# A change to a kernel

A Trainium2 kernel in raw Bass. Each change is traced through the code before it is run; then its result is given, and at the end why.

## The inputs

From the reference program:

~~~python
D_MODEL = 1024
BATCH = 1
SEQ = 256
DEPTH = 2
GRID_W = 64
CTX_LEN = 256
EPS = 1e-6
F_FLOOR = 1e-20
N_MOD = 6
HG_WIDTH = 512
HG_HEADS = 4
HG_DIM = HG_WIDTH // HG_HEADS
CHUNK = 16
SC_WIDTH = 512
SC_HALF = SC_WIDTH // 2
CONV_W = 3
IN_COLS = 5 * HG_WIDTH + 3 * SC_WIDTH
SPLITS = tuple(HG_WIDTH * i for i in range(1, 6)) + (5 * HG_WIDTH + SC_WIDTH, 5 * HG_WIDTH + 2 * SC_WIDTH)
PEER_HEADS = 8
PEER_QDIM = 256
PEER_HALF = PEER_QDIM // 2
N_KEYS = 128
N_EXPERTS = N_KEYS * N_KEYS
PEER_TOPK = 16
PEER_BLOCK = 128
N_MIXERS = 3
N_LAYERS_A = (DEPTH + 2) // N_MIXERS
N_LAYERS_B = (DEPTH + 1) // N_MIXERS
N_LAYERS_C = DEPTH // N_MIXERS
HEAD_DIM = 64
N_HEADS = D_MODEL // (2 * HEAD_DIM)
V_HEAD_DIM = 2 * HEAD_DIM
Q_BLOCK = 128
ROPE_THETA = 10000.0
D_FF = 4 * D_MODEL
HYENA_EMB_DIM = 33
HYENA_FILTER_ORDER = 64
HYENA_SHORT_WIDTH = 3
HYENA_DECAY_TARGET = 1e-2
HYENA_FAST_DECAY_PCT = 0.3
HYENA_SLOW_DECAY_PCT = 1.5
CONV_WIDTH = 31
NORM_EPS = 1e-6
LN_EPS = 1e-5
def setup_inputs(seed=0):
    out = dict(first_inputs(seed))
    for name, value in second_inputs(seed + 1).items():
        if name != "x":
            out[name + "_2"] = value
    return out
def setup_inputs(seed=0):
    import zlib
    import numpy as np
    out = dict(_drawn_inputs(seed))
    spreads = {}
    factors = {'ctx': 15.378,
     'c_ctx': 6.63,
     'norm_mlp_post_2': 2.872,
     'attn_lambda_2': 8.0,
     'attn_subln_2': 21.499,
     'hy_b_in_2': 4.31,
     'hy_b_short_2': 5.367,
     'hy_filt_freq_2': 3.697,
     'hy_b_out_2': 64.0,
     'norm_mix_pre_2': 2.779,
     'norm_mix_post_2': 2.839}
    for name, (base, spread) in spreads.items():
        noise = np.random.default_rng([zlib.crc32(name.encode()), seed]).standard_normal(out[name].shape)
        drawn = base * np.exp(spread * noise) if base else spread * noise
        out[name] = jnp.asarray(drawn.astype(out[name].dtype))
    for name, factor in factors.items():
        out[name] = (out[name] * factor).astype(out[name].dtype)
    return out
~~~

## The kernel

This version passes the check below. Parts that the changes do not touch are left out, as marked.

~~~python
from contextlib import ExitStack
import itertools
import numpy as np
import concourse.bass as bass
from concourse import mybir
from concourse.alu_op_type import AluOpType as ALU
ACT = mybir.ActivationFunctionType
AX = mybir.AxisListType.X
F32 = mybir.dt.float32
F32R = mybir.dt.float32r
U32 = mybir.dt.uint32
U8 = mybir.dt.uint8
P = 128
# ... lines 14 to 22 left out
PH, PK, TOPK = 8, 128, 16
NSEL = PH * TOPK
NEXP = PK * PK
# ... lines 26 to 46 left out
        self.split, self.m0 = split, m0
        self.count = count
def program(nc, A, out):
    ctx = ExitStack()
    place_of = {}
    def sb(name, shape, dt=F32):
        place_of[name] = -(-nc.sbuf_base // 32) * 32
        return ctx.enter_context(nc.sbuf_tensor(name, shape, dt))
    def rounded(name, shape, where, skip=0):
        return nc.alloc_sbuf_tensor_at(name, shape, F32R, offset=place_of[where] + 4 * skip)
    def sem(name):
        return ctx.enter_context(nc.semaphore(name))
    with ctx:
        ring = sb("ring", [P, 2, KT, CW])
        xs = sb("xs", [P, NT, D])
        cs = sb("cs", [P, NT, D])
        hA, hB = sb("hA", [P, NT, D]), sb("hB", [P, NT, D])
        hT = sb("hT", [P, KT, T])
        vec = sb("vec", [P, 3, D])
        GAIN, SCALE, SHIFT = range(3)
        GATE = SCALE
        pgate = sb("pgate", [P, D])
        mod_io = sb("mod_io", [P, 2, CW])
        ident = sb("ident", [P, P])
        mean_mat = sb("mean_mat", [P, P])
        masks = sb("masks", [P, 14, P], U8)
        iota16 = sb("iota16", [P, TOPK])
        states = sb("states", [P, 2, HEADS, P])
        lb = sb("lb", [P, 2, 2, HEADS])
        oml = sb("oml", [P, 2, 2, HEADS])
        convc = sb("convc", [P, 2, HEADS, 3])
        condS = sb("condS", [P, KT, 4])
        stat = sb("stat", [P, 16])
        eps = sb("eps", [P, 1])
        ARENA = 27776
        arena = sb("arena", [P, ARENA])
        W_HI = 2 * (FF // P) * T + NT * D
        hT_hi, hT_lo = rounded("hT_hi", [P, KT, T], "hT"), rounded("hT_lo", [P, KT, T], "hB")
        w_lo = rounded("w_lo", [P, 2, KT, CW], "ring")
        w_hi = rounded("w_hi", [P, 2, KT, CW], "arena", W_HI)
        hid_hi = rounded("hid_hi", [P, FF // P, T], "arena")
# ... lines 88 to 94 stand in the diff
                self.at = 0
            def take(self, *dims):
                n = int(np.prod(dims))
                flat = arena[:, self.at:self.at + n]
                self.at += n
                assert self.at <= ARENA, self.at
                if len(dims) == 1:
                    return flat
                names = "abcd"[:len(dims)]
                return flat.rearrange(f"p ({' '.join(names)}) -> p {' '.join(names)}",
                                      **{k: v for k, v in zip(names, dims)})
        ring_full = [sem(f"ring_full{s}") for s in range(2)]
        QUARTERS = 4
        part_full = [[sem(f"part_full{s}{q}") for q in range(QUARTERS)] for s in range(2)]
        high_done = sem("high_done")
        low_done = sem("low_done")
        tr_low = sem("tr_low")
        sq_done = sem("sq_done")
        hid_high = sem("hid_high")
        ring_done = sem("ring_done")
        bank_free = sem("bank_free")
        first_in = sem("first_in")
        consts_in = sem("consts_in")
        cond_ready = sem("cond_ready")
        bias_in = [sem(f"bias_in{s}") for s in range(2)]
        mod_stored = [sem(f"mod_stored{s}") for s in range(2)]
        masks_in = sem("masks_in")
        vec_full = sem("vec_full")
        vec_used = sem("vec_used")
        normed = sem("normed")
        tr_done = sem("tr_done")
        tr_out = sem("tr_out")
        lev_ready = sem("lev_ready")
        lev_mm = sem("lev_mm")
        scan_ready = sem("scan_ready")
        o_done = sem("o_done")
        o_sq = sem("o_sq")
        o_ms = sem("o_ms")
        o_root = sem("o_root")
        kr_turned = sem("kr_turned")
        kr_out = sem("kr_out")
# ... lines 136 to 142 left out
        gate_sub = sem("gate_sub")
        gate_exp = sem("gate_exp")
        picks = sem("picks")
# ... lines 146 to 156 left out
        held_out = sem("held_out")
        held_in = sem("held_in")
# ... lines 159 to 194 left out
        dve_step, act_step, pool_step = sem("dve_step"), sem("act_step"), sem("pool_step")
# ... lines 196 to 250 left out
        def mod(l, who, j):
            return mods[l, who, j * D:(j + 1) * D]
        def pre(l, who, g, j):
            return [(GAIN, g), (SHIFT, mod(l, who, j)), (SCALE, mod(l, who, j + 1))]
        X, C = 0, 1
        rows = {}
        rows["n_c0"] = pre(0, C, A["norm1_g"][0], 0)
        rows["r_c0"] = [(GATE, mod(0, C, 2))]
        rows["p_c0"] = pre(0, C, A["norm2_g"][0], 3)
        rows["n_x0"] = pre(0, X, A["norm1_g"][0], 0)
        rows["r_x0"] = [(GATE, mod(0, X, 2))]
        rows["p_x0"] = pre(0, X, A["norm2_g"][0], 3)
        rows["n_x1"] = pre(1, X, A["norm1_g"][1], 0)
        rows["n_c1"] = pre(1, C, A["norm1_g"][1], 0)
        rows["r_x1"] = [(GATE, mod(1, X, 2))]
        rows["p_x1"] = pre(1, X, A["norm2_g"][1], 3)
        rows["n_kv"] = pre(2, C, A["norm_mix_pre"][0], 0)
        rows["final"] = [(GAIN, A["final_g"])]
        rows["n_q"] = pre(2, X, A["norm_mix_pre"][0], 0)
        rows["o_0"] = [(GAIN, A["norm_mix_post"][0]), (GATE, mod(2, X, 2))]
        rows["n_m0"] = pre(2, X, A["norm_mlp_pre"][0], 3)
        rows["m_0"] = [(GAIN, A["norm_mlp_post"][0]), (GATE, mod(2, X, 5))]
        rows["n_h"] = pre(3, X, A["norm_mix_pre"][1], 0)
        rows["o_1"] = [(GAIN, A["norm_mix_post"][1]), (GATE, mod(3, X, 2)), (SHIFT, A["hy_b_out"])]
        rows["n_m1"] = pre(3, X, A["norm_mlp_pre"][1], 3)
        rows["m_1"] = [(GAIN, A["norm_mlp_post"][1]), (GATE, mod(3, X, 5))]
        stage_no, rows_in, total = {}, {}, 0
        for j, (name, rs) in enumerate(rows.items()):
            stage_no[name] = j
            total += 16 * len(rs)
            rows_in[name] = total
        norm_order = [s for s in rows if s[0] in "np" and s != "final"]
        norm_buf = {s: hB if s in ("n_x0", "p_x0", "n_x1", "n_kv") else hA for s in norm_order}
        norm_no = {s: j for j, s in enumerate(norm_order)}
        turn_no = {s: j for j, s in enumerate(
            ["n_c0", "p_c0", "n_x0", "p_x0", "n_x1", "n_c1", "p_x1", "n_kv", "kc", "n_q", "q", "kx", "ao",
             "n_m0", "n_h", "vv", "n_m1"])}
        parts_of = {"n_c0": L_in[0], "n_c1": L_in[2], "n_q": L_qkv,
                    "n_m0": L_up[0], "n_h": L_hin, "n_m1": L_up[1]}
        low_no = {s: j for j, s in enumerate(parts_of)}
        resid_no = {s: j for j, s in enumerate(
# ... lines 292 to 298 stand in the diff
        SELS = [(w, t, n, j) for j, (w, t, lo, hi) in enumerate(SEGS) for n in range(lo, hi)]
        SEG_END = list(itertools.accumulate(hi - lo for _, _, lo, hi in SEGS))
        PAIRS = [n // 2 for n in SEG_END]
        FIRST_PAIRS, ALL_PAIRS = PAIRS[4], PAIRS[6]
        def on_pe(j):
# ... lines 304 to 321 stand in the diff
            PICK_SLOTS[k] = [FIRST_PAIRS + 13 + 5 * j + i for i in range(5)]
        class Times:
            def __init__(self, norm, turn, base):
                self.norm, self.turn = norm, turn
                r = base + 4
                self.chunk = [[base, base, base + 1, base + 1], [base + 2, base + 2, base + 3, base + 3],
                              [r, r, r + 1, r + 1], [r + 1, r + 2, r + 2, r + 3]]
                self.chunk += [[r + 4 + 4 * c + b for b in range(4)] for c in range(4)]
                self.evict = [c[-1] + 1 for c in self.chunk]
# ... lines 331 to 343 stand in the diff
        SF, KF, SB, KB, Q, QF, QB, G, CG, BG = [a.take(HEADS, T) for _ in range(10)]
        HV = Q
        OSQ, ORS = SF, SB
        att = a.take(NT, HEADS, T)
        ivN = a.take(NT, HW)
        mixT = hT
        KRN = arena[:, 8 * 1024:10 * 1024].rearrange("p (d s h k) -> p d s h k", d=2, s=NT, h=HEADS)
        assert a.at <= MAIN
        a = Area()
        qrT = a.take(2 * PH, T)
        subk = a.take(2 * PH, PK)
        sc = a.take(2 * PH, PK)
        sc2 = [sc, qrT.rearrange("p j t -> p (j t)")[:, 0:2 * PH * PK].rearrange("p (j k) -> p j k", k=PK)]
        eqs2 = [b.rearrange("p j k -> p (j k)").rearrange("p (n a) -> p n a", a=TOPK) for b in sc2]
        cand = a.take(PH, TOPK, TOPK)
        vals = a.take(PH, 2, TOPK)
        vidx = a.take(PH, 2, TOPK).bitcast(U32)
        vidx_f = a.take(PH, 2, TOPK)
        top = a.take(PH, TOPK)
        pos = a.take(PH, TOPK).bitcast(U32)
        pos2 = a.take(2, NSEL).bitcast(U32)
        pos_f = a.take(2, NSEL)
        sel = a.take(2, NSEL)
        eidx_f = a.take(NSEL)
        zsum = a.take(PH)
        assert a.at <= MAIN
        a = Area()
        a.at = MAIN
        gates = a.take(2, NT, NSEL)
        eidx = a.take(2, NT, NSEL).bitcast(U32)
        uv = a.take(SLOTS, 2 * D)
        assert a.at >= W_HI + 2 * KT * CW
        ivN1 = uv[:, 0, 0:NT * HW].rearrange("p (t v) -> p t v", t=NT)
        assert MAIN + 2 * 2 * NT * NSEL // 2 + NT * HW <= W_HI
        acc = a.take(D)
        dots = a.take(4)
        coef = a.take(4)
        a = Area()
        kcN = a.take(NT, D)
        vN = a.take(2 * NT, D)
        kT = a.take(AH, 2 * T)
        assert a.at <= MAIN
# ... lines 386 to 394 left out
        assert a.at <= W_HI
        a.at = W_HI
# ... lines 397 to 401 left out
        a.at = 2 * (FF // P) * T
# ... lines 403 to 409 left out
        assert a.at >= 2 * (FF // P) * T
        idft = a.take(2, NT, T)
        assert a.at <= W_HI
        a.at = W_HI
        Vf = a.take(2, NT, D)
        vNat = a.take(NT, D)
        a.at = W_HI + 2 * KT * CW
# ... lines 417 to 426 left out
        f_spec = arena[:, a.at:a.at + 4 * D].rearrange("p (c d) -> p c d", c=2)
# ... lines 428 to 431 left out
        assert a.at <= MAIN
# ... lines 433 to 466 left out
        def weave(first, last, segment, *streams):
            due = [next(x, None) for x in streams]
            for g in range(first, last + 1):
                segment(g, first, last)
                for n, x in enumerate(streams):
                    while due[n] is not None and due[n] <= g:
                        due[n] = next(x, None)
            assert due == [None] * len(streams), due
# ... lines 475 to 478 left out
        def _(sp):
# ... lines 480 to 544 left out
            sp.wait_ge(picks, pick_no[0, 1, 3] + 1)
# ... lines 546 to 577 left out
        def _(pe):
# ... lines 579 to 684 left out
            def modulation(l):
                L = L_mod[l]
                for c in range(L.n):
                    o = ps[0:2, 2 * ((L.e0 + c) % 2), :]
                    for half in range(2):
                        yield MOD_AT[l] + 2 * c + half
# ... lines 691 to 713 left out
            def make_states(k, iv):
                for d, src in enumerate((KF, KB)):
# ... lines 716 to 781 left out
            def front_pieces(m):
                L, times, n = L_in[m], TIMES[m], {1: 1, 3: 2}[m]
# ... lines 784 to 800 left out
            def level_pieces(m):
                times, base = TIMES[m], {1: 9, 3: 25}[m]
# ... lines 803 to 833 left out
            def back_pieces(m):
                at = TIMES[m].tail
                yield at
                pe.wait_ge(scan_ready, 2)
                attend(m, range(2))
                yield at + 1
                attend(m, range(2, HEADS)).then_inc(o_done, 1)
                yield at + 3
                pe.wait_ge(bank_free, L_in[m].e0 + 7 + 3)
                mean_square(1, 2 * ((L_in[m].e0 + 7) % 2))
                yield OUT
                pe.wait_ge(mix_ready, 2)
                yield from out_pieces(L_out[m], OUT)
# ... lines 847 to 865 left out
            def peer_pieces(p, first):
                for c in range(first, 4):
                    for b in range(4):
                        yield WQ[p][c][b]
                        query(p, c, b)
                        if b == 2 and c > first:
                            yield WQ[p][c - 1][3] + 2
                            score(p, c - 1)
                yield WQ[p][3][3] + 2
                score(p, 3)
                yield WQ[p][3][3] + 3
                pe.wait_ge(score_out, 8 * p + 8)
# ... lines 878 to 892 left out
            def segment(g, first, last):
# ... lines 894 to 957 left out
            def filters():
                yield FILTERS + 1
                pe.wait_ge(filt_in, 16 * N_FILTER_TABS)
                for j in range(3):
                    if j:
                        yield FILTERS + 1 + 3 * j
# ... lines 964 to 967 left out
                for t in range(NT):
                    yield FILTERS + 10 + t
# ... lines 970 to 977 left out
                for part in range(2):
                    for ft in range(NT):
                        yield FILTERS + 14 + 2 * part + ft
# ... lines 981 to 990 left out
                yield FILTERS + 18
                pe.wait_ge(k_out, 2)
            def early_mods():
                yield 6
                modulation0(10, 11)
                yield 7
                modulation0(11, 12)
# ... lines 998 to 1004 left out
            weave(0, FIRST_PAIRS, segment,
                  itertools.chain(peer_pieces(0, 1), early_mods(), turn_norm_pieces("n_x0", TIMES[1].turn), front_pieces(1)),
                  level_pieces(1),
                  itertools.chain(back_pieces(1), turn_norm_pieces("p_x0", POST + 3), peer_pieces(1, 0),
                                  modulation(1), modulation(2), filters(),
                                  turn_norm_pieces("n_x1", TIMES[3].turn), front_pieces(3)), level_pieces(3))
# ... lines 1011 to 1033 left out
            weave(FIRST_PAIRS, ALL_PAIRS, segment,
                  itertools.chain(peer_pieces(2, 1), modulation(3), turn_norm_pieces("n_kv", KV + 3), kv_pieces()))
# ... lines 1036 to 1076 left out
        def _(act):
# ... lines 1078 to 1146 left out
            def modulation(l):
                for c in range(12):
                    yield MOD_AT[l] + 2 * c + 2
# ... lines 1150 to 1161 left out
                act.activation(s.rearrange("p h t -> p (h t)"), pair(L.e0 + c), ACT.Sigmoid)
                act.activation(k.rearrange("p h t -> p (h t)"), pair(L.e0 + c), ACT.Sigmoid,
                               scale=-1.0).then_inc(bank_free, 1)
                after(L, c)
            def take_chunk(L, c):
                if c == 2:
                    copy_features(L, 2, Q)
                elif c == 3:
                    copy_tokens(L, 3, ivN)
                else:
                    dst, func = {4: (CG, ACT.Copy), 5: (HV, ACT.Copy), 6: (BG, ACT.Copy), 7: (G, ACT.Silu)}[c]
                    copy_features(L, c, dst, func)
                after(L, c)
            def square_out(n):
                act.wait_ge(o_done, n + 1)
                act.activation(OSQ.rearrange("p h t -> p (h t)"), ps[:, 4:6, :].rearrange("p a b -> p (a b)"),
                               ACT.Square).then_inc(o_sq, 1)
            def root_out(n, bank):
                act.wait_ge(o_ms, n + 1)
                act.activation(ORS.rearrange("p h t -> p (h t)"), ps[:, bank:bank + 2, :].rearrange("p a b -> p (a b)"),
                               ACT.Sqrt, bias=eps[:, 0:1]).then_inc(o_root, 1)
            def take_states(k):
                act.wait_ge(kr_turned, k + 1)
                act.activation(KRN.rearrange("p d s h k -> p (d s) (h k)"), ps[:, 4:8, :], ACT.Copy).then_inc(kr_out, 1)
                act.wait_ge(st_done, k + 1)
                act.activation(states[:, :, :, :].rearrange("p d h v -> p d (h v)"), ps[:, 4:6, :],
                               ACT.Copy).then_inc(st_out, 1)
            def mixer0():
                L = L_in[0]
                for c in range(2):
                    forget(L, c)
                for c in range(2, 8):
                    take_chunk(L, c)
                modulation0(8, 9)
                square_out(0)
                root_out(0, 6)
                modulation0(9, 10)
                take_states(0)
            def front_pieces(m):
                L, times = L_in[m], TIMES[m]
# ... lines 1202 to 1208 stand in the diff
                    yield times.evict[c]
                    if c < 2:
                        forget(L, c)
                    else:
                        take_chunk(L, c)
            def back_pieces(m):
                at = TIMES[m].tail
                yield at + 2
                square_out(1)
                yield at + 4
                root_out(1, 2 * ((L_in[m].e0 + 7) % 2))
            def query_out(p, c):
                copy_features(L_wq[p], c, qrT[:, 4 * c:4 * c + 4, :])
            def take_score(p, c):
                for t in range(NT):
                    act.wait_ge(score_mm, 8 * p + 2 * c + t + 1)
                    act.activation(sc2[t][:, 4 * c:4 * c + 4, :].rearrange("p j k -> p (j k)"), ps[:, 4 + t, :],
                                   ACT.Copy).then_inc(score_out, 1)
            def peer_pieces(p, first):
                for c in range(first, 4):
                    yield WQ[p][c][3] + 1
                    if c > first:
                        take_score(p, c - 1)
                    query_out(p, c)
                yield WQ[p][3][3] + 3
# ... lines 1234 to 1240 stand in the diff
            def pick_exp(k):
                h = slice(k[2] * HQ, (k[2] + 1) * HQ)
                act.wait_ge(gate_sub, pick_no[k] + 1)
                act.activation(top[:, h, :], top[:, h, :], ACT.Exp).then_inc(gate_exp, 1)
            def pick_pieces(keys):
                for k in keys:
# ... lines 1247 to 1255 stand in the diff
                    act.wait_ge(dot_done, 2 * (g + 1))
                    act.activation(coef[:, c], dots[:, c], ACT.Gelu).then_inc(gelu_done, 1)
            def kv_pieces():
                for c, dst in enumerate((kcN[:, :, 0:CW], kcN[:, :, CW:D], vN[:, 0:NT, 0:CW], vN[:, 0:NT, CW:D])):
                    yield KV + 5 + 4 * c + 4
                    if c == 0:
                        act.wait_ge(picks, len(PICK_ORDER))
                    copy_tokens(L_kv, c, dst)
                yield from turn_pieces("kc", kT[:, :, 0:T], KV + 23)
            def filter_pieces():
                for j in range(3):
                    yield FILTERS + 1 + 3 * j
                    if j == 0:
                        act.wait_ge(f_arg, 1)
                    act.wait_ge(f_mm, j + 1)
                    act.activation(f_x[0:ORDER, :], ps[0:ORDER, 0, 0:T], ACT.Identity, scale=f_b[0:ORDER, 3:4],
                                   bias=f_b[0:ORDER, 4 + j:5 + j]).then_inc(f_lin, 1)
                    yield FILTERS + 3 + 3 * j
                    act.wait_ge(f_red, j + 1)
                    act.activation(f_hid[0:ORDER, :], f_x[0:ORDER, :], ACT.Sin).then_inc(f_sin, 1)
                for part in range(2):
                    yield FILTERS + 15 + 2 * part
                    act.wait_ge(k_mm, part + 1)
                    act.activation(f_spec[:, part], ps[:, 0:4, :].rearrange("p a b -> p (a b)"), ACT.Copy).then_inc(k_out, 1)
                    act.wait_ge(k_out, part + 1)
                    act.dma_start(spectra[part].rearrange("(t p) d -> p t d", p=P),
                                  f_spec[:, part].rearrange("p (t d) -> p t d", t=NT)).then_inc(spec_out, 16)
            def attention():
                for j in range(NT * AH):
                    b, par = 4 + 2 * (j % 2), j % 2
                    act.wait_ge(s_bias, j + 1)
                    if j >= 2:
                        act.wait_ge(a_turned, j - 1)
                    for half in range(2):
                        act.activation(prob[:, par, half, :], ps[:, b + half, :], ACT.Exp, scale=AD ** -0.5,
                                       bias=a_small[:, par, half:half + 1],
                                       accum_out=a_small[:, par, 2 + half:3 + half]).then_inc(s_exp, 1)
                    if j >= 1:
                        attention_out(j - 1)
                attention_out(NT * AH - 1)
# ... lines 1296 to 1305 left out
                               accum_out=ao_ms[:, j:j + 1]).then_inc(ao_sq, 1)
            def mlp(i):
                stream = [(L, c) for L in (L_up[i], L_down[i]) for c in range(8)]
                turn_norm(f"n_m{i}")
                L = L_up[i]
                for c in range(8):
                    n = 8 * i + c
                    sq = hid_sq[:, c % 2, :]
                    chunk_there(L, c)
                    if c >= 2:
                        act.wait_ge(hid, n - 1)
                    act.activation(sq, pair(L.e0 + c), ACT.Relu).then_inc(bank_free, 1)
                    act.wait_ge(bank_free, L.e0 + c + 3)
                    act.activation(sq, sq, ACT.Square).then_inc(sq_done, 1)
                    act.wait_ge(sq_done, n + 1)
                    act.activation(hid_hi[:, 4 * c:4 * c + 4, :].rearrange("p b t -> p (b t)"), sq, ACT.Copy).then_inc(hid_high, 1)
                    split_high(*stream[c + 2])
                L = L_down[i]
                for c in range(2, 8):
                    split_high(L, c)
                    if c in (5, 7):
                        b = 0 if c == 5 else 1
                        act.wait_ge(ring_done, L.g0 + 4 * b + 3 + 3)
                        e = L.e0 + b
                        act.activation(yM[:, :, b * CW:(b + 1) * CW], ps[:, 2 * (e % 2):2 * (e % 2) + 2, :],
                                       ACT.Copy).then_inc(bank_free, 1)
                root(2)
            act.wait_ge(lam_sums, 1)
            act.activation(lb[:, :, :, :], lb[:, :, :, :], ACT.Exp).then_inc(lam_exps, 1)
            def early_mods():
                for c in range(10, 12):
                    yield c - 1
                    modulation0(c, c + 1)
            modulation0(0, 4)
            root(0)
            modulation0(4, 6)
            split_high(L_in[0], 0)
            modulation0(6, 8)
            turn("n_c0", hT_hi)
            split_high(L_in[0], 1)
            mixer0()
# ... lines 1347 to 1357 stand in the diff
            turn_parts("n_c1")
            L = L_in[2]
            forget(L, 0)
            forget(L, 1)
            copy_tokens(L, 2, ivN1)
            take_states(1)
            square_out(2)
            root_out(2, 6)
            turn_norm("p_x1")
            peer_start(2)
            pick_exp((2, 0, 0))
            weave(FIRST_PAIRS, ALL_PAIRS, segment, peer_pieces(2, 1), gate_piece(3, FIRST_PAIRS), pick_pieces(PICK_ORDER[17:]), modulation(3),
                  norm_pieces("n_kv", KV), kv_pieces())
            root(0)
            wall_at(act, 0)
            turn_norm("n_q")
            for c, dst in enumerate((qN[:, :, 0:CW], qN[:, :, CW:D], kxN[:, :, 0:CW], kxN[:, :, CW:D],
                                     vN[:, NT:, 0:CW], vN[:, NT:, CW:D])):
                copy_tokens(L_qkv, c, dst)
                after(L_qkv, c)
            act.wait_ge(lam_sums, 2)
            act.activation(stat[:, 8:10], stat[:, 8:10], ACT.Exp).then_inc(lam_exps, 1)
            turn("q", qT)
            turn("kx", kT[:, :, T:2 * T])
            attention()
            turn("ao", hT)
            for c in range(2):
                copy_tokens(L_ao, c, yA[:, :, c * CW:(c + 1) * CW])
            root(2)
            wall_at(act, 1)
            mlp(0)
            wall_at(act, 2)
            act.wait_ge(tab_in, 16 * (N_ATT_TABS + N_HY_TABS))
            def spectrum(dst, n):
                for part in range(2):
                    act.wait_ge(k_mm, 2 * n + part + 1)
                    act.activation(dst[:, part].rearrange("p t (c d) -> p (t c) d", c=2), ps[:, 4:8, :],
                                   ACT.Copy).then_inc(k_out, 1)
            turn_norm("n_h")
            for c in range(6):
# ... lines 1398 to 1415 left out
        def _(dve):
# ... lines 1417 to 1480 left out
            def modulation(l):
                for c in range(12):
                    yield MOD_AT[l] + 2 * c + 2
# ... lines 1484 to 1552 left out
            def scan_update(l, queries, last):
# ... lines 1554 to 1564 left out
                for j, (b, f) in enumerate(todo):
# ... lines 1566 to 1676 left out
            def front_pieces(m):
                times, base, conv = TIMES[m], {1: 9, 3: 25}[m], {1: mixT[:, 4:8, :], 3: HV}[m]
# ... lines 1679 to 1694 left out
                        if d == 0:
                            ins.then_inc(lev_ready, 1)
                        else:
                            st.do(ins)
                            scan_update(lev, True, lambda ins: ins.then_inc(lev_ready, 1))
                        dve.wait_ge(lev_ready, base + i + 2)
                yield times.tail
                conv_centre(m, conv)
                yield times.tail + 1
                conv_sides(m, conv)
                yield times.tail + 2
                conv_gate(conv)
            def back_pieces(m):
                yield TIMES[m].tail + 5
                weigh_out(m, 1)
                for c in range(2):
                    yield OUT + 2 * c + 2
                    gated_chunk("r_x0", L_out[m], c, hB)
                residual("r_x0", L_out[m], xs, hB)
            def top16(values, index, source, rows_):
                for j in rows_:
                    st.do(dve.max(values(j)[:, 0:8], source(j)))
                st.settle()
                for j in rows_:
                    st.do(dve.max_index(index(j)[:, 0:8], values(j)[:, 0:8], source(j)))
                st.settle()
                for j in rows_:
                    st.do(dve.match_replace(source(j), values(j)[:, 0:8], source(j), NEG))
                st.settle()
                for j in rows_:
                    st.do(dve.max(values(j)[:, 8:16], source(j)))
                st.settle()
                for j in rows_:
                    st.do(dve.max_index(index(j)[:, 8:16], values(j)[:, 8:16], source(j)))
                st.settle()
            def pick(k, slots=None):
                p, t, q = k
                l, par, no = p // 2, p % 2, pick_no[k]
                sc, eqs = sc2[t], eqs2[t]
                slots = iter(slots or [0] * 5)
# ... lines 1735 to 1741 stand in the diff
                top16(lambda j: vals[:, j // 2, j % 2, :], lambda j: vidx[:, j // 2, j % 2, :],
                      lambda j: sc[:, j, :], range(2 * q * HQ, 2 * (q + 1) * HQ))
                yield next(slots)
                st.do(dve.tensor_copy(vidx_f[:, h], vidx[:, h]))
                st.do(dve.tensor_tensor(cand[:, h], vals[:, h, 0, :].unsqueeze(3).to_broadcast([P, HQ, TOPK, TOPK]),
                                        vals[:, h, 1, :].unsqueeze(2).to_broadcast([P, HQ, TOPK, TOPK]), ALU.add))
                st.settle()
                candr = cand.rearrange("p h a b -> p h (a b)")
                top16(lambda j: top[:, j, :], lambda j: pos[:, j, :], lambda j: candr[:, j, :], range(q * HQ, (q + 1) * HQ))
                yield next(slots)
                z = zsum[:, h].unsqueeze(2).to_broadcast([P, HQ, TOPK])
                st.do(dve.tensor_copy(zsum[:, h], top[:, h, 0]))
                st.settle()
                dve.tensor_tensor(top[:, h], top[:, h], z, ALU.subtract).then_inc(gate_sub, 1)
                posr = pos.rearrange("p h k -> p (h k)")[:, r]
                st.do(dve.tensor_scalar(pos2[:, 0, r], posr, 4, None, ALU.logical_shift_right))
                st.do(dve.tensor_scalar(pos2[:, 1, r], posr, TOPK - 1, None, ALU.bitwise_and))
                st.settle()
                st.do(dve.tensor_copy(pos_f[:, :, r], pos2[:, :, r]))
                st.settle()
                eq = eqs[:, r, :]
                eq4 = eq.rearrange("p (h k) a -> p h k a", h=HQ)
                for half in range(2):
                    st.do(dve.tensor_tensor(eq, pos_f[:, half, r].unsqueeze(2).to_broadcast([P, NQ, TOPK]),
                                            iota16[:, :].unsqueeze(1).to_broadcast([P, NQ, TOPK]), ALU.is_equal))
                    st.settle()
                    st.do(dve.tensor_tensor(eq4, eq4, vidx_f[:, h, half, :].unsqueeze(2).to_broadcast([P, HQ, TOPK, TOPK]),
                                            ALU.mult))
                    st.settle()
                    st.do(dve.reduce_sum(sel[:, half, r], eq, AX))
                    st.settle()
                    yield next(slots)
                st.do(dve.tensor_scalar(eidx_f[:, r], sel[:, 0, r], float(PK), float(l * NEXP), ALU.mult, ALU.add))
                st.settle()
                st.do(dve.tensor_tensor(eidx_f[:, r], eidx_f[:, r], sel[:, 1, r], ALU.add))
                st.settle()
                st.do(dve.tensor_copy(eidx[:, par, t, r], eidx_f[:, r]))
                dve.wait_ge(gate_exp, no + 1)
                st.do(dve.reduce_sum(zsum[:, h], top[:, h], AX))
                st.settle()
                st.do(dve.reciprocal(zsum[:, h], zsum[:, h]))
                st.settle()
                dve.tensor_tensor(gates[:, par, t, r].rearrange("p (h k) -> p h k", h=HQ), top[:, h], z, ALU.mult).then_inc(picks, 1)
                dve.wait_ge(picks, no + 1)
            def pick_pieces(keys):
                for k in keys:
                    yield from pick(k, PICK_SLOTS[k])
            def filter_pieces():
                yield FILTERS
# ... lines 1791 to 1795 left out
                for j in range(3):
                    yield FILTERS + 2 + 3 * j
# ... lines 1798 to 1807 left out
                for t in range(NT):
                    yield FILTERS + 10 + t
# ... lines 1810 to 1817 left out
                yield FILTERS + 12
# ... lines 1819 to 1823 left out
                yield FILTERS + 13
# ... lines 1825 to 1856 left out
            def flush(seg):
                p, t, lo, hi = SEGS[seg]
# ... lines 1859 to 1867 left out
                    dve.wait_ge(dve_added, dve_upto[SEG_END[seg]])
                    dve.tensor_tensor(acc, acc, sums, ALU.add).then_inc(sums_taken, 1)
                    dve.wait_ge(sums_taken, seg + 1)
                    st.do(dve.tensor_tensor(acc, acc, pgate[:, :], ALU.mult))
                    st.settle()
                else:
                    dve.tensor_tensor(acc, sums, pgate[:, :], ALU.mult).then_inc(sums_taken, 1)
                    dve.wait_ge(sums_taken, seg + 1)
                dst = peer_dst[p][:, t, :]
                dve.tensor_tensor(dst, dst, acc, ALU.add).then_inc(peer_out, 1)
                dve.wait_ge(peer_out, seg + 1)
            def segment(g, first, last):
                done = (2 * g - 2, 2 * g - 1) if g > first else ()
                for s in range(2):
                    if g < last:
                        dot(2 * g + s)
                    if s == 0:
                        for j in done:
                            weigh(j)
                    if done and not on_pe(done[s]):
                        add_row(done[s])
                if done and 2 * g in SEG_END:
                    flush(SEG_END.index(2 * g))
            def early_mods():
                for c in range(10, 12):
                    yield c - 1
                    modulation0(c, c + 1)
            def context_pieces():
                yield KV
                dve.wait_ge(ctx2_in, 16)
                yield from norm_pieces("n_kv", cs, KV)
            modulation0(0, 4)
            dve.wait_ge(consts_in, 16 * N_CONSTS)
            squares(cs, 0, hA)
            modulation0(4, 6)
            inverse(0)
            norm_scale("n_c0", cs)
            norm_shift("n_c0")
            modulation0(6, 8)
            turn_parts("n_c0")
# ... lines 1908 to 1914 stand in the diff
                  itertools.chain(modulation(1), modulation(2), filter_pieces(), norm_pieces("n_x1", xs, TIMES[3].norm)),
                  front_pieces(3))
            norm("n_c1", cs)
            L = L_in[2]
            for d in range(2):
                forget(2, d)
            for lev in range(LEVELS):
                if lev < LEVELS - 1:
                    scan_update(lev, False, st.do)
                    st.settle()
                else:
                    scan_update(lev, False, lambda ins: ins.then_inc(scan_ready, 1))
            weigh_out(3, 2)
            gated("r_x1", L_out[3], xs, hA)
            norm("p_x1", xs)
            run(pick((2, 0, 0)))
            weave(FIRST_PAIRS, ALL_PAIRS, segment, pick_pieces(PICK_ORDER[17:]), modulation(3), context_pieces())
            rms(xs, 0, hA)
            dve.wait_ge(vec_full, rows_in["final"])
            for t in range(NT):
                ins = dve.scalar_tensor_tensor(xs[:, t, :], xs[:, t, :], stat[:, t:t + 1], vec[:, GAIN, :], ALU.mult, ALU.mult)
                if t < NT - 1:
                    st.do(ins)
            ins.then_inc(resid, 1)
            dve.wait_ge(resid, resid_no["final"] + 1)
            dve.sem_inc(vec_used, 1)
            wall_at(dve, 0)
            norm("n_q", xs)
            dve.wait_ge(tab_in, 16 * N_ATT_TABS)
            for j in range(2):
                ins = dve.tensor_tensor_reduce(lam_tmp[:, j, :], lam_in[:, 2 * j, :], lam_in[:, 2 * j + 1, :], 1.0, 0.0,
                                               ALU.mult, ALU.add, stat[:, 8 + j:9 + j])
                if j == 0:
                    st.do(ins)
            ins.then_inc(lam_sums, 1)
            st.do(dve.tensor_scalar(subln, subln, 1.0 - LAM_INIT, None, ALU.mult))
            for src, e in ((qN, L_qkv.e0 + 1), (kxN, L_qkv.e0 + 3)):
                for c in range(2):
                    after(L_qkv, e - 1 - L_qkv.e0 + c)
                dve.wait_ge(bank_free, e + 3)
                for t in range(NT):
                    v = src[:, t, :]
                    a4 = v.rearrange("p (h c x f) -> p h c x f", h=2 * AH, c=2, x=2)
# ... lines 1958 to 2075 left out
        def _(pool):
# ... lines 2077 to 2081 left out
            for j, (p, t, n, seg) in enumerate(SELS):
                if n % NQ == 0:
                    pool.wait_ge(picks, pick_no[p, t, n // NQ] + 1)
# ... lines 2085 to 2090 left out
                at = bass.IndirectOffsetOnAxis(ap=eidx[:, p % 2, t, n:n + 1], axis=0)
                pool.indirect_dma_start(uv[:, j % SLOTS, :], None, A["peer_uv"], at).then_inc(uv_full[j % SLOTS], 16)
# ... lines 2093 to 2136 left out
def lay_out(i):
# ... lines 2138 to 2151 left out
    r["subkT"] = sk.transpose(0, 4, 1, 2, 3).reshape(sk.shape[0], P, 2 * PH, PK)
# ... lines 2153 to 2165 left out
def kernel(**inputs):
# ... lines 2167 to 2171 left out
    for name, v in {**lay_out(given), **tables()}.items():
        v = np.ascontiguousarray(v)
        arrays["in_" + name] = v
        A[name] = nc.dram_tensor("in_" + name, v.shape, mybir.dt.from_np(v.dtype), kind="ExternalInput").ap()
    out = nc.dram_tensor("out", (1, T, D), F32, kind="ExternalOutput").ap()
# ... lines 2177 to 2179 left out
~~~

## The check

Each version is built for the chip and then run in the instruction-level simulator with its race detector on. The run must end, and the outputs must be finite and agree with the reference within bounds. A version can fail by a data race, a semaphore race, a deadlock, NaN or inf, wrong values, a read of memory that it has not written, or a refusal by the build. The simulator fills memory that was never written with NaN and refuses most reads of bytes that still belong to an earlier tile. The race detector takes semaphore waits and drains, with what follows from them, as order. Queue order serves between TensorE's matmuls and transposes, except in the row-tile case below; on another engine it does not order a compute instruction's write after an earlier compute instruction's read, whatever the distance. It also counts as data races, when nothing orders them, two engines on one PSUM bank and 32-partition quadrant, reads included; two matmuls from different row tiles of one tiling mode into one bank and quadrant; and two Pool instructions in which different Q7 cores both read or both write the same 16 partitions, the cores being counted from each operand's start partition. A wait on an engine's compute instruction covers its earlier compute instructions. Most reads of SBUF or PSUM bytes last written under another tensor's name are refused, padding included.

## Change 1, to the kernel above

~~~diff
--- before.py
+++ after.py
@@ -88,7 +88,7 @@
         hid_lo = rounded("hid_lo", [P, FF // P, T], "arena", FF // P * T)
         ps = ctx.enter_context(nc.psum_tensor("ps", [P, 8, 512], F32))
         spectra = nc.dram_tensor("spectra", [2, T, D], F32, kind="Internal").ap()
-        held = nc.dram_tensor("held", [P, 2 * PH - 2 * PH // 4, PK], F32, kind="Internal").ap()
+        held = nc.dram_tensor("held", [P, PH, PK], F32, kind="Internal").ap()
         mods = nc.dram_tensor("mods", [4, 2, 6 * D], F32, kind="Internal").ap()
         class Area:
             def __init__(self):
@@ -292,7 +292,7 @@
             ["r_c0", "r_x0", "r_x1", "final", "o_0", "m_0", "o_1", "m_1"])}
         PARTS = 4
         HQ, NQ = PH // PARTS, NSEL // PARTS
-        SEGS = [(0, 0, 0, NSEL), (0, 1, 0, NQ), (1, 0, 0, NSEL), (1, 1, 0, NSEL), (0, 1, NQ, NSEL),
+        SEGS = [(0, 0, 0, NSEL), (0, 1, 0, 2 * NQ), (1, 0, 0, NSEL), (1, 1, 0, NSEL), (0, 1, 2 * NQ, NSEL),
                 (2, 0, 0, NSEL), (2, 1, 0, NSEL)]
         PEER_GATE = [mod(0, C, 5), mod(0, X, 5), mod(0, C, 5), mod(1, X, 5)]
         GATE_OF = [0, 0, 1, 1, 2, 3, 3]
@@ -304,18 +304,18 @@
             return (j % 2 == 1 and SELS[j][3] not in (3, 6)) or j < 24
         pe_upto = list(itertools.accumulate((on_pe(j) for j in range(len(SELS))), initial=0))
         dve_upto = [j - n for j, n in enumerate(pe_upto)]
-        PICK_ORDER = [(0, 0, 0), (0, 1, 0), (0, 0, 1), (0, 0, 2), (0, 0, 3),
+        PICK_ORDER = [(0, 0, 0), (0, 1, 0), (0, 0, 1), (0, 0, 2), (0, 0, 3), (0, 1, 1),
                       (1, 0, 0), (1, 0, 1), (1, 0, 2), (1, 0, 3), (1, 1, 0), (1, 1, 1), (1, 1, 2), (1, 1, 3),
-                      (0, 1, 1), (0, 1, 2), (0, 1, 3)]
+                      (0, 1, 2), (0, 1, 3)]
         PICK_ORDER += [(2, t, q) for t in range(NT) for q in range(PARTS)]
         pick_no = {k: j for j, k in enumerate(PICK_ORDER)}
         PICK_SLOTS = {}
-        for k, at in zip(PICK_ORDER[1:5], (0, 4, 7, 10)):
+        for k, at in zip(PICK_ORDER[1:6], (0, 4, 7, 10, 13)):
             PICK_SLOTS[k] = [at, at, at + 1, at + 1, at + 2]
-        for j, k in enumerate(PICK_ORDER[5:13]):
-            PICK_SLOTS[k] = [58 + 5 * j + i for i in range(5)]
-        for j, k in enumerate(PICK_ORDER[13:16]):
-            PICK_SLOTS[k] = [101 + 5 * j + i for i in range(5)]
+        for j, k in enumerate(PICK_ORDER[6:14]):
+            PICK_SLOTS[k] = [61 + 5 * j + i for i in range(5)]
+        for j, k in enumerate(PICK_ORDER[14:16]):
+            PICK_SLOTS[k] = [104 + 5 * j + i for i in range(5)]
         for k, at in zip(PICK_ORDER[17:20], (4, 7, 10)):
             PICK_SLOTS[k] = [FIRST_PAIRS + at + i // 2 for i in range(5)]
         for j, k in enumerate(PICK_ORDER[20:]):
@@ -331,13 +331,13 @@
                 self.queries = r + 3
                 self.level = [r + 4 + i for i in range(16)]
                 self.tail = r + 21
-        TIMES = {1: Times(4, 8, 10), 3: Times(PAIRS[3], PAIRS[3] + 3, PAIRS[3] + 5)}
-        OUT, POST = 41, 46
+        TIMES = {1: Times(4, 8, 13), 3: Times(PAIRS[3], PAIRS[3] + 3, PAIRS[3] + 5)}
+        OUT, POST = 44, 49
         WQ = {0: [[], [0, 0, 1, 1], [2, 2, 3, 3], [4, 4, 5, 5]],
-              1: [[52 + (4 * c + b) * 3 // 4 for b in range(4)] for c in range(4)]}
+              1: [[55 + (4 * c + b) * 3 // 4 for b in range(4)] for c in range(4)]}
         WQ[2] = [[FIRST_PAIRS + x for x in c] for c in WQ[0]]
-        MOD_AT = {1: 84, 2: 108, 3: FIRST_PAIRS + 36}
-        FILTERS = 136
+        MOD_AT = {1: 96, 2: 120, 3: FIRST_PAIRS + 36}
+        FILTERS = 148
         KV = FIRST_PAIRS + 66
         MAIN = 13 * 1024
         a = Area()
@@ -1202,7 +1202,7 @@
                 yield times.evict[0]
                 if m == 1:
                     act.wait_ge(held_out, 16)
-                    act.wait_ge(picks, 5)
+                    act.wait_ge(picks, 6)
                 else:
                     act.wait_ge(spec_out, 32)
                 for c in range(8):
@@ -1234,7 +1234,7 @@
                 take_score(p, 3)
                 if p == 0:
                     act.wait_ge(score_out, 8)
-                    act.dma_start(held, sc2[1][:, 2 * HQ:, :]).then_inc(held_out, 16)
+                    act.dma_start(held, sc2[1][:, 4 * HQ:, :]).then_inc(held_out, 16)
             def peer_start(p):
                 query_out(p, 0)
                 take_score(p, 0)
@@ -1247,9 +1247,9 @@
                     yield PICK_SLOTS[k][2]
                     pick_exp(k)
             def reload_piece():
-                yield PICK_SLOTS[0, 1, 1][0] - 2
-                act.wait_ge(picks, pick_no[0, 1, 1])
-                act.dma_start(sc2[1][:, 2 * HQ:, :], held).then_inc(held_in, 16)
+                yield PICK_SLOTS[0, 1, 2][0] - 2
+                act.wait_ge(picks, pick_no[0, 1, 2])
+                act.dma_start(sc2[1][:, 4 * HQ:, :], held).then_inc(held_in, 16)
             def segment(g, first, last):
                 if g < last:
                     c = slice((g % 2) * 2, (g % 2 + 1) * 2)
@@ -1347,11 +1347,11 @@
             turn_norm("p_c0")
             peer_start(0)
             pick_exp((0, 0, 0))
-            weave(0, FIRST_PAIRS, segment, peer_pieces(0, 1), pick_pieces(PICK_ORDER[1:5]),
+            weave(0, FIRST_PAIRS, segment, peer_pieces(0, 1), pick_pieces(PICK_ORDER[1:6]),
                   itertools.chain(early_mods(), gate_piece(0, 12), gate_piece(1, PAIRS[1] + 2), gate_piece(2, PAIRS[3] + 2)),
                   norm_pieces("n_x0", TIMES[1].norm, TIMES[1].turn), front_pieces(1), back_pieces(1),
                   itertools.chain(norm_pieces("p_x0", POST), peer_pieces(1, 0)),
-                  pick_pieces(PICK_ORDER[5:13]), reload_piece(), pick_pieces(PICK_ORDER[13:16]),
+                  pick_pieces(PICK_ORDER[6:14]), reload_piece(), pick_pieces(PICK_ORDER[14:16]),
                   itertools.chain(modulation(1), modulation(2), filter_pieces(), norm_pieces("n_x1", TIMES[3].norm)),
                   front_pieces(3))
             root(0)
@@ -1735,7 +1735,7 @@
                 yield next(slots)
                 h = slice(q * HQ, (q + 1) * HQ)
                 r = slice(q * NQ, (q + 1) * NQ)
-                if k == (0, 1, 1):
+                if k == (0, 1, 2):
                     dve.wait_ge(held_in, 16)
                 if p != 0 or t == 0 or q == 0:
                     dve.wait_ge(score_out, 8 * p + 2 * q + t + 1)
@@ -1908,7 +1908,7 @@
             mixer0()
             norm("p_c0", cs)
             run(pick((0, 0, 0)))
-            weave(0, FIRST_PAIRS, segment, pick_pieces(PICK_ORDER[1:5]), early_mods(),
+            weave(0, FIRST_PAIRS, segment, pick_pieces(PICK_ORDER[1:6]), early_mods(),
                   norm_pieces("n_x0", xs, TIMES[1].norm), front_pieces(1),
                   itertools.chain(back_pieces(1), norm_pieces("p_x0", xs, POST)),
                   pick_pieces(PICK_ORDER[5:16]),
~~~

### Trace

1. Hunks in order.
- `held` (DRAM) goes from [P,12,PK] to [P,8,PK].
- `SEGS`: segment 1 grows to 2*NQ selections, and segment 4 starts at 2*NQ.
- `PICK_ORDER`: (0,1,1) moves to index 5. The slices that build `PICK_SLOTS` become [1:6], [6:14] and [14:16].
- `TIMES[1]` base goes 10→13, `OUT`/`POST` 41/46→44/49, `WQ[1]` 52→55, `MOD_AT` to 96/120, `FILTERS` 136→148.
- ACT `front_pieces`: `picks` wait 5→6.
- ACT store and reload: `sc2[1][:, 2*HQ:]` becomes `4*HQ:`, and the reload is keyed on (0,1,2).
- ACT weave: pick streams become [1:6], [6:14] and [14:16].
- DVE `pick`: the `held_in` wait moves to (0,1,2).
- DVE weave: the first pick stream becomes [1:6]. The line `pick_pieces(PICK_ORDER[5:16])` is context and stays.

2. Shapes of `held`. PH=8 and HQ=2, so `4*HQ:` of 16 rows gives 8 rows, which equals PH. The store and the reload both match the new tensor. Quarter 1 of tile 1 uses rows 4..7, which are no longer saved, so it must be picked before the arena is reused. Quarters 2 and 3 use rows 8..15, which are saved. Sizes agree.

3. Segments. NSEL=128 and NQ=32, so SEG_END = 128, 192, 320, 448, 512, 640, 768 and PAIRS = 64, 96, 160, 224, 256, 320, 384. FIRST_PAIRS stays 256. The Pool wait at n=32 of (0,1) is for `pick_no[0,1,1]+1` = 6. Segment 4 starts at n=64, where n%NQ==0, and so waits for (0,1,2). These are consistent.

4. Slots. (0,1,1) gets [13,13,14,14,15]. (1,0,0) gets 61..65 and (1,1,3) gets 96..100. (0,1,2) gets 104..108 and (0,1,3) gets 109..113. The reload piece sits at 102 and waits `picks` >= 14, intended to mean that indices 0..13 are finished. `MOD_AT` 96 plus 24 is 120, plus 24 is 144, below `FILTERS` 148. `WQ[1]` runs 55..66, the same offset of 3 as `POST` and `OUT`. The timetable is coherent.

5. Does (0,1,1) have its scores without a wait? For p=0, t=1, q=1 the `score_out` wait is skipped. Earlier on the same engine (0,0,3) waited `score_out` >= 0+6+0+1 = 7. The scores for chunk 1, tile 1 are increment 4, so that wait covers them.

6. Arena reuse. `evict[0]` of TIMES[1] is chunk[0][-1]+1 = 14+1 = 15. ACT waits `picks` >= 6 there before writing into the shared arena. With one pick per key, the sixth increment comes at the end of (0,1,1), on DVE at g=15. For a single pass the wait is right.

7. Which keys does each engine run in the first weave? ACT runs 1..5, 6..13 and 14..15, each once. DVE runs [1:6] = 1..5, then [5:16] = 5..15. Index 5 is `(0, 1, 1)` and appears in both DVE streams. Question: does the second stream skip it, or is it harmless? `pick_pieces` is `yield from pick(k, PICK_SLOTS[k])` with no test of prior completion, so it is emitted a second time with the same slots 13,13,14,14,15. `weave` accepts this: each stream advances while due <= g and all end at None, so the assertion does not stop it.

8. By hand at g=13, on DVE. Stream 0 runs `top16` on `sc2[1]` rows 4,5,6,7 (the `match_replace` puts NEG over the best 8), then `cand` and the second `top16` into `top[:, 2:4]`. Later in the same g the duplicate stream runs `top16` on the same rows, whose best 8 are gone. `vals`, `vidx`, `top` and `pos` now hold ranks from 9 on. `held_in` is not involved because the key is not (0,1,2). The values are already wrong, though finite.

9. By hand at g=14, on DVE. Stream 0 emits `dve.tensor_tensor(top[:, h], top[:, h], z, ALU.subtract).then_inc(gate_sub, 1)`, bringing `gate_sub` to 6, then the two `eq` halves. No `gate_exp` wait comes until after slot 15. The duplicate then emits `dve.tensor_copy(zsum[:, h], top[:, h, 0])` and a second in-place subtract on `top[:, h]`, with `gate_sub` reaching 7.

10. ACT at slot `PICK_SLOTS[k][2]` = 14: `act.wait_ge(gate_sub, pick_no[k] + 1)`, i.e. 6, then Exp in place on `top[:, h, :]`. Nothing holds it until the duplicate is finished; the sixth increment belongs to stream 0. Does anything on DVE between the two copies wait for this Exp? The wait `dve.wait_ge(gate_exp, no + 1)` stands at the end of each copy, in slot 15. `early_mods` yields only 9 and 10. ACT's first eviction for m=1 is at 15, after the Exp in ACT's queue, and itself needs `picks` >= 6, which comes only at g=15. So DVE could not have waited on it at 14. Parts of the DVE front and norm streams are left out, but any completion later than that Exp would require the slot-15 pick. The ACT read/write of `top[:, 2:4]` and DVE's second copy and subtract are unordered: a data race.

11. More of the same at g=15. Stream 0 raises `picks` to 6 and the duplicate still has its tail to do: `sel`, `eidx_f`, `zsum`, `gates` and `eidx[:, 0, 1, 32:64]`. At `picks` >= 6 ACT may start writing the arena. Pool may start gathering through `eidx` for n=32..63 as far as its slots allow. Afterwards `picks` is one too high, so (1,0,0) looks finished early and the reload at 102 can pass at 14 with only 13 distinct keys done.

12. Deadlock? The extra increments only make waits easier, and `gate_exp` >= 6 is met once by ACT and stays met. The duplicate's `gate_exp` wait therefore passes. `gate_sub` and `picks` are raised by DVE alone in these lines, so the surplus weakens later waits but does not put different engines in competition for them.

13. Weighing. The resized `held`, segments and timetable close. The duplicated key does not. The wrong ranks of step 8 are certain but would appear only at output comparison. The unordered ACT Exp against the duplicate's DVE access to `top` is met during the run at pair 14, on any schedule. The forecast is a data race reported first, with wrong values behind it.

Verdict before the run: it fails with a data race (chance of passing: 3 in 100).

### Result

The version failed with a data race.

~~~text
RaceCondition: Single-core race (core 0)
READ(arena) without proper synchronization with prior op WRITE(arena) which is Activation instruction #110, but this READ is only synchronized with Activation instructions through #108.
Prior Instruction I-7452 : ACT Activation wait:S[gate_sub]>=6 out=[dt.float32@arena_set+11040:[[27776, 128], [1, 32]]] in=[dt.float32@arena_set+11040:[[27776, 128], [1, 32]], 0, 1, 0] func=ActivationFunctionType.Exp  update:S[gate_exp]++1
Current Instruction I-10251 : DVE TensorCopy wait:S[dve_step]>=440 out=[dt.float32@arena_set+12162:[[27776, 128], [1, 2]]] in=[dt.float32@arena_set+11040:[[27776, 128], [16, 2]]]  update:S[dve_step]++1
~~~

## Trying a fix

Steps 7 and 10 found it. Activation's Exp waits `gate_sub` >= 6 and writes 32 elements at 11040, `top[:, 2:4]`; DVE's TensorCopy into 12162, `zsum[:, 2:4]`, is the duplicate of (0, 1, 1). The unchanged `PICK_ORDER[5:16]` must start at 6, as on ACT.

~~~diff
--- before.py
+++ after.py
@@ -1912,5 +1912,5 @@
                   norm_pieces("n_x0", xs, TIMES[1].norm), front_pieces(1),
                   itertools.chain(back_pieces(1), norm_pieces("p_x0", xs, POST)),
-                  pick_pieces(PICK_ORDER[5:16]),
+                  pick_pieces(PICK_ORDER[6:16]),
                   itertools.chain(modulation(1), modulation(2), filter_pieces(), norm_pieces("n_x1", xs, TIMES[3].norm)),
                   front_pieces(3))
~~~

DVE then picks keys 1 to 5 and 6 to 15 once each, so `gate_sub` and `picks` again match `pick_no`. The sixth pick ends at 15, where ACT evicts; the fourteenth ends at 100, before the reload at 102. Rows 4 to 7 are neither stored nor touched by the `held` copy. No space changes. The remaining risk is a shifted slot in PE, SP or DVE lines left out, which the first fault could have hidden. Chance of passing: 88 in 100.

The patched version passed the check.

The pass confirms that each key is now picked once on DVE and that the shifted timetable, the smaller `held` and the later reload hold together in the simulator; the patched version was not run on a chip. The patch cures the fault and gives up nothing of the change. No hunk was tested alone. ACT's slices `[1:6]`, `[6:14]` and `[14:16]` need no mending.

## Why change 1 failed

The Trainium skill's architecture overview says that the engines run in parallel and are ordered only by semaphores. Before the change the DVE slices `[1:5]` and `[5:16]` met without overlapping, so each wait counted its own key.

A chip would be harmed too. Apart from the race, the first copy's `match_replace` has already put NEG over the best eight scores, so by the code the second pick selects wrong experts (not run).

The trace in hindsight. The forecast was right, and by the real cause. Step 7 decided it by listing the keys each engine runs in the first weave. Steps 9 and 10 found the racing pair.

One sentence of step 10 is false: not every ACT completion after that Exp needs the slot-15 pick. The Gelu of pair 15 follows the Exp in ACT's queue and waits only for `dot_done`, and the DVE `segment` emits those dots before its slot-15 pieces. They still come after the duplicate's copy at pair 14, so the conclusion stands. Step 11 wrongly counts `sel` in the duplicate's tail: both of its reductions stand before the slot-15 yield, and the tail only reads it.

Step 10 reasoned partly about left-out DVE streams; the message settles that no wait there orders the pair. The wrong ranks of step 8 and the surplus `picks` of step 11 were not run to a comparison. The patched version has neither, since each key is picked once.

To carry over. When a change moves a key within an ordered list that several engines slice by literal index, write out the keys each engine's streams run, unchanged slices included, and check that each engine that handles the keys runs each of them exactly once, calls outside the streams included.
